# A change to a kernel

A Trainium2 kernel in Tile. Each change is traced through the code before it is run; then its result is given, and at the end why.

## The inputs

From the reference program:

~~~python
D_MODEL = 2048
BATCH = 1
SEQ = 512
DEPTH = 1
HEAD_DIM = 64
D_MIX = D_MODEL
SWA_HEADS = D_MIX // (2 * HEAD_DIM)
SWA_KV_HEADS = SWA_HEADS // 4
SB_HEADS = D_MIX // (2 * HEAD_DIM)
GQA_GROUP = SWA_HEADS // SWA_KV_HEADS
WINDOW = 128
BLOCK = 128
N_BUCKETS = 32
MAX_DISTANCE = 128
D_FF = 4 * D_MODEL
EPS = 1e-6
SWA_Q_W = SWA_HEADS * HEAD_DIM
SWA_KV_W = SWA_KV_HEADS * HEAD_DIM
SB_W = SB_HEADS * HEAD_DIM
D_IN = SWA_Q_W + 2 * SWA_KV_W + 3 * SB_W
D_CAT = SWA_Q_W + SB_W
kernel_name = "hymba_swa_sink_stickbreaking_sqrelu"
_drawn_inputs = setup_inputs
def setup_inputs(seed: int = 0) -> dict:
    key = jax.random.key(seed)
    ks = jax.random.split(key, 13)
    f32 = jnp.float32
    x = jax.random.normal(ks[0], (BATCH, SEQ, D_MODEL), f32)
    norm_attn_g = 1.0 + 0.02 * jax.random.normal(ks[1], (DEPTH, D_MODEL), f32)
    w_in = jax.random.normal(ks[2], (DEPTH, D_MODEL, D_IN), f32) * D_MODEL ** -0.5
    q_norm_g = 1.0 + 0.02 * jax.random.normal(ks[3], (DEPTH, HEAD_DIM), f32)
    k_norm_g = 1.0 + 0.02 * jax.random.normal(ks[4], (DEPTH, HEAD_DIM), f32)
    sinks = 0.5 * jax.random.normal(ks[5], (DEPTH, SWA_HEADS), f32)
    rel_bias = 0.5 * jax.random.normal(ks[6], (N_BUCKETS, SWA_HEADS), f32)
    swa_out_g = 1.0 + 0.02 * jax.random.normal(ks[7], (DEPTH, SWA_Q_W), f32)
    sb_out_g = 1.0 + 0.02 * jax.random.normal(ks[8], (DEPTH, SB_W), f32)
    w_out = jax.random.normal(ks[9], (DEPTH, D_CAT, D_MODEL), f32) * D_CAT ** -0.5
    norm_mlp_g = 1.0 + 0.02 * jax.random.normal(ks[10], (DEPTH, D_MODEL), f32)
    w_up = jax.random.normal(ks[11], (DEPTH, D_MODEL, D_FF), f32) * D_MODEL ** -0.5
    w_down = jax.random.normal(ks[12], (DEPTH, D_FF, D_MODEL), f32) * D_FF ** -0.5
    return {"x": x, "norm_attn_g": norm_attn_g, "w_in": w_in, "q_norm_g": q_norm_g,
            "k_norm_g": k_norm_g, "sinks": sinks, "rel_bias": rel_bias,
            "swa_out_g": swa_out_g, "sb_out_g": sb_out_g, "w_out": w_out,
            "norm_mlp_g": norm_mlp_g, "w_up": w_up, "w_down": w_down}
def setup_inputs(seed=0):
    import zlib
    import numpy as np
    out = dict(_drawn_inputs(seed))
    spreads = {}
    factors = {'q_norm_g': 4.68,
     'k_norm_g': 5.938,
     'sinks': 31.144,
     'swa_out_g': 76.833,
     'sb_out_g': 80.678,
     'norm_mlp_g': 14.3}
    for name, (base, spread) in spreads.items():
        noise = np.random.default_rng([zlib.crc32(name.encode()), seed]).standard_normal(out[name].shape)
        drawn = base * np.exp(spread * noise) if base else spread * noise
        out[name] = __import__('jax').numpy.asarray(drawn.astype(out[name].dtype))
    for name, factor in factors.items():
        out[name] = (out[name] * factor).astype(out[name].dtype)
    return out
~~~

## The kernel

This version passes the check below. Parts that the changes do not touch are left out, as marked.

~~~python
import math
from collections import deque
from contextlib import ExitStack
from functools import partial
import numpy as np
import concourse.bass as bass
import concourse.tile as tile
from concourse import mybir
from concourse._compat import with_exitstack
F32 = mybir.dt.float32
F32R = mybir.dt.float32r
AF = mybir.ActivationFunctionType
ALU = mybir.AluOpType
AX = mybir.AxisListType
PSUM = bass.MemoryType.PSUM
DRAM = bass.MemoryType.DRAM
P = 128
T = 512
NT = T // P
D = 2048
KD = D // P
DFF = 8192
DH = 64
NH = 16
NB = 32
QW, KVW, SBW = 1024, 256, 1024
O1, O2, O3, O4, O5 = QW, QW + KVW, QW + 2 * KVW, QW + 2 * KVW + SBW, QW + 2 * KVW + 2 * SBW
EPS = 1e-6
NEG = -1.0e30
RV = 384
LAG = 11
CHAIN = 3
LN_SCALE = 2.0 ** -44
def bias_select():
    max_exact = NB // 2
    d = np.arange(P)
    ratio = np.maximum(d, 1).astype(np.float32) / max_exact
    large = max_exact + (np.log(ratio) / math.log(128 / max_exact) * (NB - max_exact)).astype(np.int32)
    bucket = np.where(d < max_exact, d, np.minimum(large, NB - 1))
    e = np.zeros((NB + 1, RV), np.float32)
    for i in range(RV):
        dist = 255 - i
        if 0 <= dist < P:
            e[bucket[dist], i] = 1.0
        else:
            e[NB, i] = NEG
    return e
@with_exitstack
def hymba_layer(ctx: ExitStack, tc: tile.TileContext, x, norm_attn_g, w_in, q_norm_g, k_norm_g,
# ... lines 50 to 54 left out
    const = ctx.enter_context(tc.tile_pool(name="const", bufs=1))
    dram = ctx.enter_context(tc.tile_pool(name="dram", bufs=1, space=DRAM))
    wst = ctx.enter_context(tc.tile_pool(name="wst", bufs=4))
    whl = ctx.enter_context(tc.tile_pool(name="whl", bufs=4))
    sm = ctx.enter_context(tc.tile_pool(name="sm", bufs=4))
    pp = ctx.enter_context(tc.tile_pool(name="pp", bufs=4, space=PSUM))
    pa = ctx.enter_context(tc.tile_pool(name="pa", bufs=4, space=PSUM))
    odd, even, attn = ExitStack(), ExitStack(), ExitStack()
    big = {1: odd.enter_context(tc.tile_pool(name="big1", bufs=KD // 2)),
           0: even.enter_context(tc.tile_pool(name="big0", bufs=KD // 2))}
    edge = ctx.enter_context(tc.tile_pool(name="edge", bufs=1, side="right"))
    edge.tile([P, 120], F32, name="pad_right")
    once = attn.enter_context(tc.tile_pool(name="once", bufs=1, side="right"))
    qkp = attn.enter_context(tc.tile_pool(name="qkp", bufs=7, side="right"))
    vp = attn.enter_context(tc.tile_pool(name="vp", bufs=8, side="right"))
    wtp = attn.enter_context(tc.tile_pool(name="wtp", bufs=2, side="right"))
    wk = attn.enter_context(tc.tile_pool(name="wk", bufs=2, side="right"))
    def bank(name):
        return pa.tile([P, 512], F32, tag="pa", name=name)
    def split(st, hi, lo):
        cast = nc.scalar.copy(out=hi, in_=st)
        nc.vector.tensor_tensor(out=lo, in0=st, in1=hi.bitcast(F32), op=ALU.subtract)
        return cast
    def wchunk(load, name, perm=None):
        st = wst.tile([P, 2, 512], F32, tag="st", name=f"st_{name}")
        load(st)
        hi = whl.tile([P, 2, 512], F32R, tag="hi", name=f"hi_{name}")
        lo = whl.tile([P, 2, 512], F32R, tag="lo", name=f"lo_{name}")
        if perm is None:
            split(st, hi, lo)
        else:
# ... lines 86 to 90 left out
        return hi, lo
    last_in = [None]
    def cols(w, c0):
        v = w.rearrange("(k p) c -> p k c", p=P)
        def load(st, c):
            last_in[0] = nc.sync.dma_start(out=st, in_=v[:, 2 * c:2 * c + 2, c0:c0 + 512])
        return lambda c: partial(load, c=c)
    def mm3(ps, a, b, first, last):
        (ah, al), (bh, bl) = a, b
        nc.tensor.matmul(ps, ah, bh, start=first, stop=False)
        nc.tensor.matmul(ps, ah, bl, start=False, stop=False)
        nc.tensor.matmul(ps, al, bh, start=False, stop=last)
    ident = const.tile([P, P], F32, name="ident")
    nc.scalar.dma_start(out=ident, in_=eye)
    NG = 50
    gT = const.tile([P, NG], F32, name="gT")
    gin = wk.tile([16, P], F32, tag="wb", name="gin")
    nc.scalar.dma_start(out=gin, in_=norm_attn_g.rearrange("o (k p) -> (o k) p", p=P))
    xv = x.rearrange("(t p) c -> p t c", p=P)
    ss1 = const.tile([P, NT, 4], F32, name="ss1")
    hT = []
    kv_src = cols(w_in, O1)
    def xblock(n):
        xb = wtp.tile([P, NT, 512], F32, tag="wt", name=f"xb{n}")
        if n == 0:
            nc.sync.dma_start(out=xb[:, :, 0:256], in_=xv[:, :, 0:256])
            kv_parts.append(wchunk(kv_src(0), "kv0"))
            nc.sync.dma_start(out=xb[:, :, 256:512], in_=xv[:, :, 256:512])
        else:
            nc.sync.dma_start(out=xb, in_=xv[:, :, n * 512:(n + 1) * 512])
        return xb
    def xpose(n, xb):
        for kk in range(4):
            k = 4 * n + kk
            tr = bank(f"xt{k}")
            for t in range(NT):
                nc.tensor.transpose(tr[:, t * P:(t + 1) * P], xb[:, t, kk * P:(kk + 1) * P], ident)
            h = big[k % 2].tile([P, 2, T], F32R, tag="big", name=f"hT{k}")
            nc.scalar.mul(out=h[:, 0], in_=tr, mul=gT[:, k:k + 1])
            nc.vector.scalar_tensor_tensor(out=h[:, 1], in0=tr, scalar=gT[:, k:k + 1],
                                           in1=h[:, 0].bitcast(F32), op0=ALU.mult, op1=ALU.subtract)
            hT.append(h)
    def xsquares(n, xb):
        for t in range(NT):
            junk = wk.tile([P, 512], F32, tag="wd", name=f"jx{n}_{t}")
            nc.scalar.activation(out=junk, in_=xb[:, t], func=AF.Square, accum_out=ss1[:, t, n:n + 1])
    kv_parts = []
    gps = bank("gps")
    nc.tensor.transpose(gps[:, 0:16], gin, ident[0:16, 0:16])
    nc.vector.tensor_copy(out=gT[:, 0:16], in_=gps[:, 0:16])
    xbs = [xblock(0)]
    ps_kv = [pp.tile([P, 512], F32, tag="pp", name=f"ps_kv{m}") for m in range(4)]
    def kv_products(n, parts):
        for cc, (hi, lo) in enumerate(parts):
            for m in range(4):
                ms = slice(m * P, (m + 1) * P)
                for kk in range(2):
                    k = 4 * n + 2 * cc + kk
                    mm3(ps_kv[m], (hi[:, kk, ms], lo[:, kk, ms]), (hT[k][:, 0], hT[k][:, 1]), k == 0, k == KD - 1)
    for n in range(4):
        if n:
            kv_parts = [wchunk(kv_src(2 * n), f"kv{2 * n}")]
        if n + 1 < 4:
            xbs.append(xblock(n + 1))
        kv_parts.append(wchunk(kv_src(2 * n + 1), f"kv{2 * n + 1}"))
        xpose(n, xbs[n])
        if n + 1 < 4:
            kv_products(n, kv_parts)
        xsquares(n, xbs[n])
    graw = wk.tile([NG, P], F32, tag="wa", name="graw")
# ... lines 161 to 168 left out
    nc.tensor.transpose(gps2[:, 0:NG], graw, ident[0:NG, 0:NG])
    nc.vector.tensor_copy(out=gT[:, 16:NG], in_=gps2[:, 16:NG])
    nc.vector.tensor_scalar(out=gT[:, 48:49], in0=gT[:, 48:49], scalar1=0.125, scalar2=None, op0=ALU.mult)
    lnb = const.tile([P, 1], F32, name="lnb")
    nc.vector.memset(lnb, 0.5 * math.log(LN_SCALE))
    epsb = const.tile([P, 1], F32, name="epsb")
    nc.vector.memset(epsb, EPS * LN_SCALE)
    c15 = const.tile([P, 1], F32, name="c15")
    nc.vector.memset(c15, 1.5)
    ones2 = const.tile([P, 2], F32, name="ones2")
    nc.vector.memset(ones2, 1.0)
    bo32 = wk.tile([P, P], F32, tag="wb", name="bo32")
    nc.vector.memset(bo32, 0.0)
    for s in range(2):
        nc.vector.memset(bo32[s * DH:(s + 1) * DH, s * DH:(s + 1) * DH], 1.0 / DH)
    bo = const.tile([P, P], F32R, name="bo")
    nc.vector.tensor_copy(out=bo, in_=bo32)
    def rsqrt(ms, y, t1):
        nc.scalar.activation(out=y, in_=ms, func=AF.Ln, scale=LN_SCALE)
        nc.scalar.activation(out=y, in_=y, func=AF.Exp, scale=-0.5, bias=lnb)
        nc.scalar.square(out=t1, in_=y)
        nc.vector.tensor_tensor(out=t1, in0=ms, in1=t1, op=ALU.mult)
        nc.vector.tensor_scalar(out=t1, in0=t1, scalar1=-0.5, scalar2=1.5, op0=ALU.mult, op1=ALU.add)
        nc.vector.tensor_tensor(out=y, in0=y, in1=t1, op=ALU.mult)
    def rnorm(sums, n, r, name):
        ms = sm.tile([P, NT], F32, tag="ms", name=f"ms_{name}")
        t1 = sm.tile([P, NT], F32, tag="t1", name=f"t1_{name}")
        nc.vector.tensor_scalar(out=ms, in0=sums, scalar1=1.0 / n, scalar2=EPS, op0=ALU.mult, op1=ALU.add)
        rsqrt(ms, r, t1)
    def spread(r, dst, name):
        ps = bank(f"sp_{name}")
        for t in range(NT):
            nc.tensor.transpose(ps[:, t * P:(t + 1) * P], r[:, t:t + 1].broadcast_to([P, P]), ident)
        nc.vector.tensor_copy(out=dst, in_=ps)
    r1 = const.tile([P, NT], F32, name="r1")
    r1s = sm.tile([P, NT], F32, tag="rs", name="r1s")
    nc.vector.tensor_reduce(out=r1s, in_=ss1, axis=AX.X, op=ALU.add)
    rnorm(r1s, D, r1, "r1")
    rbc = once.tile([P, T], F32, name="rbc")
    spread(r1, rbc, "r1")
    kv_products(3, kv_parts)
    sel_sb = wk.tile([NB + 1, RV], F32, tag="wc", name="sel_sb")
    nc.scalar.dma_start(out=sel_sb, in_=sel)
    rb = const.tile([NB + 1, NH], F32, name="rb")
    nc.vector.memset(rb, 1.0)
    nc.scalar.dma_start(out=rb[0:NB], in_=rel_bias)
    sink = const.tile([P, NH], F32, name="sink")
# ... lines 216 to 218 left out
    rv = wk.tile([NH, RV], F32, tag="we", name="rv")
    nc.vector.tensor_copy(out=rv, in_=bps[0:NH, 0:RV])
    skew = dram.tile([NH, P, RV], F32, name="skew")
    nc.scalar.dma_start(out=skew, in_=rv.rearrange("h (o i) -> h o i", o=1).broadcast_to([NH, P, RV]))
    def bias_ap(h):
        a = skew[h]
        return bass.AP(tensor=a.tensor, offset=a.offset + P - 1, ap=[[RV - 1, P], [1, 2 * P]])
    chains, units, flight, clock = [], deque(), deque(), [0]
    def enqueue(pair_units):
        for u in pair_units:
            units.append((clock[0] + LAG, u))
    def pump():
        clock[0] += 1
        chains[:] = [g for g in chains if next(g, None) is not None]
        if clock[0] % 2:
            begun = bool(units) and units[0][0] <= clock[0]
            if begun:
                begin, end = units.popleft()[1]
                begin()
                flight.append(end)
            flight.append(None) if not begun and flight else None
        elif len(flight) > 1:
            end = flight.popleft()
            if flight[0] is None:
                flight.clear()
            end()
    def drain():
        while units or flight:
            pump()
    def group_T(src, name, evac, perm=None, after=None):
        ps, done = [pp.tile([P, 512], F32, tag="pp", name=f"ps_{name}{m}") for m in range(4)], []
        for c in range(KD // 2):
            hi, lo = wchunk(src(c), f"{name}{c}", perm)
            for m in range(4):
                ms = slice(m * P, (m + 1) * P)
                for kk in range(2):
                    k = 2 * c + kk
                    mm3(ps[m], (hi[:, kk, ms], lo[:, kk, ms]), (hT[k][:, 0], hT[k][:, 1]),
                        k == 0, k == KD - 1)
                if c == KD // 2 - 1:
                    done.append(evac(m, ps[m]))
                if m % 2:
                    pump()
# ... lines 262 to 264 left out
    def hilo(src, o):
        nc.scalar.copy(out=o[:, 0], in_=src)
        nc.gpsimd.tensor_tensor(out=o[:, 1], in0=src, in1=o[:, 0].bitcast(F32), op=ALU.subtract)
    def evacuated(ps, by, name):
        f = wk.tile([P, T], F32, tag="nf", bufs=4, name=f"f_{name}")
        nc.vector.scalar_tensor_tensor(out=f, in0=ps, scalar=by, in1=rbc, op0=ALU.mult, op1=ALU.mult)
        return f
    def normed(ps, gcol, name):
        qf = evacuated(ps, 1.0, name)
        o = qkp.tile([P, 2, T], F32R, tag="qk", name=f"hl_{name}")
        def chain():
            sq = wk.tile([P, T], F32, tag="wb", name=f"sq_{name}")
            nc.scalar.square(out=sq, in_=qf)
            sh = wk.tile([P, T], F32R, tag="wc", name=f"sh_{name}")
            nc.scalar.copy(out=sh, in_=sq)
            sl = wk.tile([P, T], F32R, tag="wd", name=f"sl_{name}")
            nc.vector.tensor_tensor(out=sl, in0=sq, in1=sh.bitcast(F32), op=ALU.subtract)
            for _ in range(CHAIN):
                yield True
            mp = bank(f"mp_{name}")
            nc.tensor.matmul(mp, bo, sh, start=True, stop=False)
            nc.tensor.matmul(mp, bo, sl, start=False, stop=True)
            y = wk.tile([P, T], F32, tag="wc", name=f"y_{name}")
            t1 = wk.tile([P, T], F32, tag="wd", name=f"qt_{name}")
            nc.scalar.activation(out=y, in_=mp, func=AF.Ln, scale=LN_SCALE, bias=epsb)
            nc.scalar.activation(out=y, in_=y, func=AF.Exp, scale=-0.5, bias=lnb)
            nc.scalar.square(out=t1, in_=y)
            nc.vector.scalar_tensor_tensor(out=t1, in0=mp, scalar=EPS, in1=t1, op0=ALU.add, op1=ALU.mult)
            nc.scalar.activation(out=t1, in_=t1, func=AF.Identity, scale=-0.5, bias=c15)
            nc.vector.scalar_tensor_tensor(out=qf, in0=qf, scalar=gT[:, gcol:gcol + 1], in1=y,
                                           op0=ALU.mult, op1=ALU.mult)
            nc.vector.tensor_tensor(out=qf, in0=qf, in1=t1, op=ALU.mult)
            hilo(qf, o)
        g = chain()
        next(g)
        chains.append(g)
        return o
    def scaled(ps, by, name):
        f = evacuated(ps, by, name)
        o = qkp.tile([P, 2, T], F32R, tag="qk", name=f"hl_{name}")
        hilo(f, o)
        return o
    oscr = dram.tile([2 * 8, P, T], F32, name="oscr")
    const.tile([P, 24], F32, name="pad_left")
    sm.tile([P, 32], F32, tag="pad", bufs=1, name="pad_small")
    S = [once.tile([P, T], F32, name=f"S{b}") for b in range(2)]
    def finish_o(av, branch, c, keep=False):
        if c == 0:
            nc.scalar.square(out=S[branch], in_=av)
        else:
            sq = wk.tile([P, T], F32, tag="we", name=f"osq{branch}_{c}")
            nc.scalar.square(out=sq, in_=av)
            nc.gpsimd.tensor_tensor(out=S[branch], in0=S[branch], in1=sq, op=ALU.add)
        if keep:
            return parts(av, branch, c)
        o = wk.tile([P, T], F32, tag="we", name=f"o{branch}_{c}")
        nc.scalar.copy(out=o, in_=av)
        nc.sync.dma_start(out=oscr[8 * branch + c], in_=o)
        return None
    def parts(src, branch, c):
        g = gT[:, 32 + 8 * branch + c:33 + 8 * branch + c]
        o = big[branch].tile([P, 2, T], F32R, tag="big", name=f"ohl{branch}_{c}")
        nc.scalar.mul(out=o[:, 0], in_=src, mul=g)
        nc.vector.scalar_tensor_tensor(out=o[:, 1], in0=src, scalar=g, in1=o[:, 0].bitcast(F32),
                                       op0=ALU.mult, op1=ALU.subtract)
        return o
    def fetch(branch, c):
        f = wk.tile([P, T], F32, tag="we", name=f"of{branch}_{c}")
        nc.sync.dma_start(out=f, in_=oscr[8 * branch + c])
        return parts(f, branch, c)
    def kv_evac(m, ps):
        if m < 2:
            return normed(ps, 49, f"k{m}")
        return evacuated(ps, 1.0, f"v{m}")
    kT0, kT1, vf0, vf1 = [kv_evac(m, ps_kv[m]) for m in range(4)]
    kT = [kT0, kT1]
    va = [vp.tile([P, KVW], F32, tag="v", name=f"va{t}") for t in range(NT)]
    def va_turn():
        yield True
        for t in range(NT):
            tr = bank(f"vt{t}")
            for m, f in enumerate((vf0, vf1)):
                nc.tensor.transpose(tr[:, m * P:(m + 1) * P], f[:, t * P:(t + 1) * P], ident)
            nc.vector.tensor_copy(out=va[t], in_=tr[:, 0:KVW])
    chains.append(va_turn())
    def swa_pair(g, m, q, turned):
        c = 4 * g + m
        k = kT[g]
        heads = (8 * g + m, 8 * g + m + 4)
        bias = []
        def load_bias():
            bias.append(wk.tile([P, 2, 2 * P], F32, tag="bias", bufs=4, name=f"bias{c}"))
            with tc.issue_after(last_in[0].ins):
                for s in range(2):
                    nc.sync.dma_start(out=bias[0][:, s], in_=bias_ap(heads[s]))
        prs_of = {}
        def scores(hf):
            sc = [bank(f"sc{c}_{hf}{s}") for s in range(2)]
            for nn in range(2):
                n = 2 * hf + nn
                k0 = max(n - 1, 0) * P
                o0 = nn * 256 if n else P
                for a, b in ((0, 0), (0, 1), (1, 0)):
                    for s in range(2):
                        rows = slice(s * DH, (s + 1) * DH)
                        nc.tensor.matmul(sc[s][:, o0:o0 + 256], q[rows, a, n * P:(n + 1) * P],
                                         k[rows, b, k0:k0 + 256],
                                         start=(a == 0 and b == 0), stop=(a == 1))
            return sc
        def softmax(hf, sc):
            prs = []
            bt = bias[0]
            for s in range(2):
                h = heads[s]
                pr = wk.tile([P, 2, 256], F32, tag=("wa", "wb")[s], name=f"pr{c}_{hf}{s}")
                scv = sc[s].rearrange("p (n k) -> p n k", n=2)
                if hf == 0:
                    nc.gpsimd.memset(pr[:, 0, 0:P], NEG)
                    nc.vector.tensor_tensor(out=pr[:, 0, P:], in0=scv[:, 0, P:], in1=bt[:, s, P:], op=ALU.add)
                    nc.vector.tensor_tensor(out=pr[:, 1], in0=scv[:, 1], in1=bt[:, s], op=ALU.add)
                else:
                    nc.vector.tensor_tensor(out=pr, in0=scv,
                                            in1=bt[:, s:s + 1].broadcast_to([P, 2, 256]), op=ALU.add)
                mx = sm.tile([P, 2], F32, tag="mx", name=f"mx{c}_{hf}{s}")
                nc.vector.tensor_reduce(out=mx, in_=pr, axis=AX.X, op=ALU.max)
                nm = sm.tile([P, 2], F32, tag="nm", name=f"nm{c}_{hf}{s}")
                nc.vector.tensor_scalar(out=nm, in0=mx, scalar1=sink[:, h:h + 1], scalar2=-1.0,
                                        op0=ALU.max, op1=ALU.mult)
                den = sm.tile([P, 2], F32, tag="den", name=f"den{c}_{hf}{s}")
                es = sm.tile([P, 2], F32, tag="es", name=f"es{c}_{hf}{s}")
                for nn in range(2):
                    nc.scalar.activation(out=pr[:, nn], in_=pr[:, nn], func=AF.Exp, bias=nm[:, nn:nn + 1],
                                         accum_out=den[:, nn:nn + 1])
                nc.scalar.activation(out=es, in_=nm, func=AF.Exp, bias=sink[:, h:h + 1])
                nc.vector.tensor_tensor(out=den, in0=den, in1=es, op=ALU.add)
                nc.vector.reciprocal(out=den, in_=den)
                for nn in range(2):
                    nc.gpsimd.tensor_scalar(out=pr[:, nn], in0=pr[:, nn], scalar1=den[:, nn:nn + 1],
                                            scalar2=1.0, op0=ALU.mult, op1=ALU.mult)
                prs.append(pr)
            return prs
        def turn(hf, prs):
            b0 = 1 if hf == 0 else 0
            f0 = 0 if hf == 0 else 3 * P
            for s in range(2):
                tr = bank(f"ptr{c}_{hf}{s}")
                prf = prs[s].rearrange("p n k -> p (n k)")
                for b in range(b0, 4):
                    nc.tensor.transpose(tr[:, b * P:(b + 1) * P], prf[:, b * P:(b + 1) * P], ident)
                nc.vector.tensor_copy(out=turned[m][:, s, f0:f0 + (4 - b0) * P], in_=tr[:, b0 * P:])
        def begin(hf):
            if hf == 0:
                load_bias()
            prs_of[hf] = softmax(hf, scores(hf))
        def end(hf):
            if hf == 0:
                turned[m] = wtp.tile([P, 2, 7 * P], F32, tag="wt", name=f"pt{c}")
            turn(hf, prs_of.pop(hf))
            if hf == 0 or m % 2 == 0:
                return
            for s in range(2):
                kv = slice((2 * g + s) * DH, (2 * g + s + 1) * DH)
                av = bank(f"av{c}_{s}")
                for j in (0, 2, 1, 3):
                    n = min(256, T - j * P)
                    for r in range(2):
                        nc.tensor.matmul(av[r * DH:(r + 1) * DH, j * P:j * P + n], va[j][:, kv],
                                         turned[m - 1 + r][:, s, j * 256:j * 256 + n],
                                         start=(j == 0), stop=(j == 3))
                finish_o(av, 0, 4 * g + 2 * s + m // 2)
        return [(partial(begin, hf), partial(end, hf)) for hf in range(2)]
    qperm = (lambda st: st.rearrange("p (s m d) -> p m s d", s=2, m=4, d=DH),
             lambda st: st.rearrange("p (m s d) -> p m s d", s=2, m=4, d=DH))
    for g in range(2):
        qs = group_T(cols(w_in, 512 * g), f"qa{g}_", lambda m, ps, g=g: normed(ps, 48, f"q{g}{m}"), perm=qperm)
        turned = {}
        for m in range(4):
            enqueue(swa_pair(g, m, qs[m], turned))
    def v_group(o):
        ps = [pp.tile([P, 512], F32, tag="pp", name=f"ps_v{o}{t}") for t in range(NT)]
        src = cols(w_in, O5 + 512 * o)
        vs = []
        for c in range(KD // 2):
            hi, lo = wchunk(src(c), f"v{o}_{c}")
            for t in range(NT):
# ... lines 450 to 453 left out
                if c == KD // 2 - 1:
                    v = vp.tile([P, 512], F32, tag="v", name=f"v{o}_{t}")
                    nc.scalar.mul(out=v, in_=ps[t], mul=r1[:, t:t + 1])
                    vs.append(v)
                if t % 2:
                    pump()
        return vs
    def sb_pair(c, q, k, vs, keep):
        wt, ws_of = [], {}
        def scores(i):
            wn = max((i + 1) * P, 256)
            sc = [bank(f"z{c}_{i}{s}") for s in range(2)]
            for a, b in ((0, 0), (0, 1), (1, 0)):
                for s in range(2):
                    rows = slice(s * DH, (s + 1) * DH)
                    nc.tensor.matmul(sc[s][:, 0:wn], q[rows, a, i * P:(i + 1) * P], k[rows, b, 0:wn],
                                     start=(a == 0 and b == 0), stop=(a == 1))
            return sc
        def weights(i, sc):
            w = (i + 1) * P
            dg = slice(i * P, (i + 1) * P)
            ws = []
            for s in range(2):
                z = sc[s][:, 0:w]
                a = wk.tile([P, 512], F32, tag=("wa", "wc")[s], name=f"a{c}_{i}{s}")[:, 0:w]
                b = wk.tile([P, 512], F32, tag=("wb", "wd")[s], name=f"b{c}_{i}{s}")[:, 0:w]
                nc.scalar.activation(out=a, in_=z, func=AF.Abs)
                nc.scalar.activation(out=a, in_=a, func=AF.Exp, scale=-1.0)
                nc.scalar.activation(out=a, in_=a, func=AF.Ln, bias=1.0)
                nc.vector.scalar_tensor_tensor(out=b, in0=z, scalar=0.0, in1=a, op0=ALU.max, op1=ALU.add)
                nc.gpsimd.affine_select(out=b[:, dg], in_=b[:, dg], pattern=[[-1, P]], compare_op=ALU.is_gt,
                                        fill=0.0, base=0, channel_multiplier=1)
                nc.vector.tensor_tensor_scan(out=a[:, ::-1], data0=ones2[:, 0:1].broadcast_to([P, w]),
                                             data1=b[:, ::-1], initial=0.0, op0=ALU.mult, op1=ALU.add)
                nc.vector.tensor_tensor(out=b, in0=z, in1=a, op=ALU.subtract)
                nc.gpsimd.affine_select(out=b[:, dg], in_=b[:, dg], pattern=[[-1, P]], compare_op=ALU.is_gt,
                                        fill=NEG, base=0, channel_multiplier=1)
                nc.scalar.activation(out=b, in_=b, func=AF.Exp)
                ws.append(b)
            return ws
        def turn(i, ws):
            w = (i + 1) * P
            for s in range(2):
                tr = bank(f"wtr{c}_{i}{s}")
                for j in range(i + 1):
                    nc.tensor.transpose(tr[:, j * P:(j + 1) * P], ws[s][:, j * P:(j + 1) * P], ident)
                nc.vector.tensor_copy(out=wt[s][:, 0:i + 1, i * P:w],
                                      in_=tr[:, 0:w].rearrange("p (j q) -> p j q", q=P))
        def begin(i):
            ws_of[i] = weights(i, scores(i))
        def end(i):
            if i == 0:
                wt.extend(wtp.tile([P, 4, 512], F32, tag="wt", name=f"wt{c}_{s}") for s in range(2))
            turn(i, ws_of.pop(i))
            if i < 3:
                return
            av = bank(f"bv{c}")
            cc = c % 4
            for j in range(4):
                for s in range(2):
                    nc.tensor.matmul(av[s * DH:(s + 1) * DH, j * P:],
                                     vs[j][:, (2 * cc + s) * DH:(2 * cc + s + 1) * DH],
                                     wt[s][:, j, j * P:], start=(j == 0), stop=(j == 3))
            o = finish_o(av, 1, c, keep)
            if o is not None:
                ohl[1, c] = o
        return [(partial(begin, i), partial(end, i)) for i in range(4)]
    ohl = {}
    def fetch_a(c):
        if c:
            ohl[0, c - 1] = fetch(0, c - 1)
    qkv = w_in[:, O3:O5].rearrange("(k p) (s c) -> p k s c", p=P, s=2)
    for o in range(2):
        vs = v_group(o)
        for hq in range(2):
            qd = 2 * o + hq
            def src(c, qd=qd):
                def load(st):
                    for kk in range(2):
                        nc.sync.dma_start(out=st[:, kk].rearrange("p (s c) -> p s c", s=2),
                                          in_=qkv[:, 2 * c + kk, :, qd * 256:(qd + 1) * 256])
                return load
            q0, q1, k0, k1 = group_T(src, f"qk{qd}_",
                                     lambda m, ps, qd=qd: scaled(ps, 0.125 if m < 2 else 1.0, f"b{qd}{m}"),
                                     after=fetch_a if qd == 3 else None)
            for pr, (q, k) in enumerate(((q0, k0), (q1, k1))):
                c = 2 * qd + pr
                enqueue(sb_pair(c, q, k, vs, keep=(qd == 3)))
    def branch_scale(b):
        ps = bank(f"rs{b}")
        for t in range(NT):
            nc.tensor.matmul(ps[:, 2 * t:2 * t + 2], S[b][:, t * P:(t + 1) * P], ones2, start=True, stop=True)
        r = const.tile([P, NT], F32, name=f"rb{b}")
        rnorm(ps[:, 0:2 * NT].rearrange("p (t o) -> p t o", o=2)[:, :, 0], QW, r, f"b{b}")
        return r
    wo = w_out.rearrange("(k p) n -> p k n", p=P)
    ascr = dram.tile([4, P, NT, 512], F32, name="ascr")
    def out_group(b, n, evac, ahead=None, between=None, within=None):
        ps = [pp.tile([P, 512], F32, tag="pp", name=f"ps_o{b}{n}{t}") for t in range(NT)]
        for c2 in range(4):
            def load(st, c2=c2):
                nc.sync.dma_start(out=st, in_=wo[:, 8 * b + 2 * c2:8 * b + 2 * c2 + 2, n * 512:(n + 1) * 512])
            hi, lo = wchunk(load, f"o{b}{n}{c2}")
            if ahead:
                ahead(c2)
            for t in range(NT):
                ts = slice(t * P, (t + 1) * P)
# ... lines 561 to 566 left out
                if t % 2:
                    pump()
                if within and (c2, t) == (1, 1):
                    within()
            if between and c2 in (1, 2):
                between(c2 - 1)
    def fetch_two(b):
        def ahead(c2):
            for c in (2 * c2, 2 * c2 + 1):
                if (b, c) not in ohl:
                    ohl[b, c] = fetch(b, c)
        return ahead
    rs, xs_of = {}, {}
    def evac_a(n, t, ps):
        xs = xs_of.pop(t)
        nc.vector.scalar_tensor_tensor(out=xs, in0=ps, scalar=rs[0][:, t:t + 1], in1=xs, op0=ALU.mult, op1=ALU.add)
        nc.sync.dma_start(out=ascr[n, :, t], in_=xs)
    def ahead_a(n, fetching):
        def ahead(c2):
            if fetching:
                fetching(c2)
            if c2 == 2:
                for t in range(NT):
                    xs_of[t] = wk.tile([P, 512], F32, tag="bias", bufs=4, name=f"xs{n}{t}")
                    nc.sync.dma_start(out=xs_of[t], in_=xv[:, t, n * 512:(n + 1) * 512])
        return ahead
    def scale_a():
        rs[0] = branch_scale(0)
    for n in range(4):
        out_group(0, n, evac_a, within=scale_a if n == 0 else None, ahead=ahead_a(n, fetch_two(0) if n == 0 else fetch_two(1) if n == 3 else None))
    drain()
    even.close()
    HP = T // 2
    KP = KD // 2
    G = DFF // 256
    x2scr = dram.tile([4, P, NT, 512], F32, name="x2scr")
    ss2 = const.tile([P, NT, 4], F32, name="ss2")
    rp = const.tile([P, NT], F32, name="rp")
# ... lines 605 to 608 left out
    def begin_b(c2):
        if c2 == 1:
            rs[1] = branch_scale(1)
            attn.close()
            for k in range(6):
                hp[k] = mlp.enter_context(tc.tile_pool(name=f"h2_{k}", bufs=1, side="right"))
            pools["sp"] = mlp.enter_context(tc.tile_pool(name="sp", bufs=2, side="right"))
            pools["xw"] = tail.enter_context(tc.tile_pool(name="xw", bufs=4, side="right"))
    h2 = {}
    xts = {}
    def evac_b(n, t, ps):
        xt = pools["xw"].tile([P, 512], F32, tag="xt", name=f"x2_{n}{t}")
# ... lines 621 to 623 left out
        xs = pools["xw"].tile([P, 512], F32, tag="xs", bufs=5, name=f"xs2_{n}{t}")
        nc.scalar.activation(out=xs, in_=xt, func=AF.Square, accum_out=ss2[:, t, n:n + 1])
        xts[n, t] = xt, xs
        if n == 0:
            if t < NT - 1:
                return
            ms = sm.tile([P, NT], F32, tag="ms", name="ms_rp")
# ... lines 631 to 638 left out
    def turn_x2(n, kk, banks):
        k = 2 * n + kk
        hq = (pools["aba"] if k == KP - 1 else pools["xw"]).tile([P, 8, HP], F32, tag="a" if k == KP - 1 else "hq",
                                                                 bufs=1, name=f"hq{k}")
        trs, gains = [], [gT[:, 16 + 2 * k + r:17 + 2 * k + r] for r in range(2)]
        for r in range(2):
            tr = banks.tile([P, 512], F32, tag="pa" if banks is pa else "pp", name=f"x2t{k}{r}")
            c0 = (2 * kk + r) * P
            for t in range(NT):
                nc.tensor.transpose(tr[:, t * P:(t + 1) * P], xts[n, t][:, c0:c0 + P], ident)
            trs.append(tr.rearrange("p (b t) -> p b t", b=2))
            nc.scalar.mul(out=hq[:, 1:3] if r else hq[:, 0::7], in_=trs[r], mul=gains[r])
        hi = hp[k].tile([P, 7, HP], F32R, name=f"h2h{k}", tag=f"h{k}")
        lo = hp[k].tile([P, 7, HP], F32R, name=f"h2l{k}", tag=f"l{k}")
# ... lines 653 to 657 left out
    wu = w_up.rearrange("(k p) c -> p k c", p=P)
    raws, sums, parts_u, last_sum = {}, {}, {}, [None]
    def u_load(i):
        if i < G * KP // 2:
            g, c = divmod(i, KP // 2)
            st = wst.tile([P, 4, 256], F32, tag="st", name=f"st_u{i}")
            nc.sync.dma_start(out=st, in_=wu[:, 4 * c:4 * c + 4, g * 256:(g + 1) * 256])
            raws[i] = st.rearrange("p (a k) (r c) -> p a (k r) c", a=2, r=2)
    def u_sums(i):
        if i < G * KP // 2:
            w = raws[i]
            s_ = pools["sp"].tile([P, 2, 4, P], F32, tag="s", name=f"s_u{i}")
            for o, a, b, op in ((s_[:, :, 0], w[:, :, 0], w[:, :, 2], ALU.add),
                                (s_[:, :, 2], w[:, :, 1], w[:, :, 0], ALU.subtract),
                                (s_[:, :, 1], s_[:, :, 0], w[:, :, 1], ALU.subtract),
                                (s_[:, :, 3], w[:, :, 3], s_[:, :, 1], ALU.subtract)):
                last_sum[0] = nc.gpsimd.tensor_tensor(out=o, in0=a, in1=b, op=op)
            sums[i] = s_
    def u_split(i):
        if i < G * KP:
            w = raws[i // 2][:, i % 2]
            hi = whl.tile([P, 7, P], F32R, tag="hi", name=f"hi_u{i}")
            lo = whl.tile([P, 7, P], F32R, tag="lo", name=f"lo_u{i}")
            parts_u[i] = hi, lo
            s_ = sums[i // 2][:, i % 2]
            split(w[:, 1:4], hi[:, 0:3], lo[:, 0:3])
            split(s_, hi[:, 3:7], lo[:, 3:7])
    U_PRODUCTS = ((0, 0, 0, 0), (2, 1, 1, 0), (1, 6, 3, 1), (3, 3, 2, 0), (5, 5, 2, 1), (4, 4, 1, 1), (6, 2, 3, 0))
    def u_products(i, ps):
        g, k = divmod(i, KP)
        (wh, wl), (hh, hl) = parts_u.pop(i), h2[k]
        begun = set()
        for a, b, n, half in U_PRODUCTS:
            o = ps[n][:, half * HP:(half + 1) * HP]
            first = k == 0 and n not in begun
            begun.add(n)
            nc.tensor.matmul(o, wh[:, a], hh[:, b], start=first, stop=False, skip_group_check=True)
            nc.tensor.matmul(o, wh[:, a], hl[:, b], start=False, stop=False, skip_group_check=True)
            nc.tensor.matmul(o, wl[:, a], hh[:, b], start=False, stop=(k == KP - 1), skip_group_check=True)
    ac = [dram.tile([7, P, 2, 4, HP], F32, name=f"ac{c}") for c in range(G // 4)]
    def u_finish(g, ps, ew):
        w, x_, y, z = [b.rearrange("p (h t) -> p h t", h=2) for b in ps]
        p1 = ew.tile([P, HP], F32, tag="p1", name=f"p1_{g}")
        e = ew.tile([P, 5, HP], F32, tag="e", name=f"e{g}")
        u = ew.tile([P, 2, HP], F32, tag="u", name=f"u{g}")
# ... lines 703 to 723 left out
        ah = ew.tile([P, 7, HP], F32R, tag="ah", name=f"ah{g}")
        al = ew.tile([P, 7, HP], F32R, tag="al", name=f"al{g}")
# ... lines 726 to 735 left out
    def u_step(i, ps, finishing):
        if i % 2 == 0:
            u_load(i // 2 + 4)
            u_sums(i // 2 + 2)
        u_split(i + 2)
        u_products(i, ps)
        if finishing is not None:
            next(finishing, None)
    def u_begin(c2):
        if c2 == 3:
            for i in range(4):
                u_load(i)
            u_sums(0)
            u_split(0)
            u_sums(1)
    for n in range(4):
        out_group(1, n, evac_b, ahead={0: begin_b, 3: u_begin}.get(n),
                  between=None if n == 0 else lambda kk, n=n: turn_x2(n - 1, kk, pa))
    u_split(1)
    odd.close()
    rwa = ctx.enter_context(tc.tile_pool(name="rwa", bufs=2))
    aba = pools["aba"] = ctx.enter_context(tc.tile_pool(name="aba", bufs=1))
    hp[6] = hp[7] = ctx.enter_context(tc.tile_pool(name="h67", bufs=1))
    def u_banks(g):
        pool, tag = ((pa, "pa"), (pp, "pp"))[g % 2]
        return [pool.tile([P, 512], F32, tag=tag, name=f"ps_u{g}{m}") for m in range(4)]
    ps = u_banks(0)
    for i in range(KP):
        if i in (1, 2):
            turn_x2(3, i - 1, pp)
        u_step(i, ps, None)
    q2 = const.tile([P, NT], F32, name="q2")
    t2 = const.tile([P, NT], F32, name="t2")
    nc.vector.tensor_reduce(out=q2, in_=ss2, axis=AX.X, op=ALU.add)
    nc.vector.tensor_scalar(out=t2, in0=q2, scalar1=1.0 / D, scalar2=EPS, op0=ALU.mult, op1=ALU.add)
    for _ in range(2):
# ... lines 772 to 775 left out
    ew = left.enter_context(tc.tile_pool(name="ew", bufs=1))
    NC = G // 4
    wd = w_down.rearrange("(g r p) n -> r p g n", r=2, p=P)
    raw, tsum, act, parts_d = {}, {}, {}, {}
    last_cast = [None]
    def d_products(cj):
        if cj:
            return (("P1", 0, "B11", 0, False), ("P5", 3, "T1", 2, False), ("P7", 5, "T3", 3, False),
                    ("P6", 4, "T2", 1, False), ("P2", 1, "B21", 0, True), ("P3", 6, "B22", 2, True),
                    ("P4", 2, "T4", 3, True))
        return (("P1", 0, "B11", 0, False), ("P3", 6, "B22", 1, False), ("P2", 1, "B21", 0, True),
                ("P5", 3, "T1", 2, False), ("P7", 5, "T3", 3, False), ("P6", 4, "T2", 1, False),
                ("P4", 2, "T4", 3, True))
    ORDER = [p[1] for p in d_products(1)]
    def d_load(cj, r):
        if cj < 2 * NC:
            c, j = divmod(cj, 2)
            for h in range(2):
                pool = rwa if (4 * cj + 2 * r + h) % 6 < 2 else rwb
                st = pool.tile([P, 2, 1024], F32, tag="rw", name=f"st_d{cj}{r}{h}")
                nc.sync.dma_start(out=st, in_=wd[1 - r, :, 4 * c + 2 * h:4 * c + 2 * h + 2,
                                                 j * 1024:(j + 1) * 1024])
                for n in range(2):
                    raw[cj, f"B{r + 1}{n + 1}", h] = st[:, :, n * 512:(n + 1) * 512]
    def d_act(c, i):
        if c < NC:
            if (c, i) not in act:
                act[c, i] = (aba if i == ORDER[0] else abb).tile([P, 2, 4, HP], F32R, tag="a", name=f"ad{c}{i}")
            nc.sync.dma_start(out=act[c, i].bitcast(F32), in_=ac[c][i])
    def d_sum(cj, name):
        if cj < 2 * NC:
            a, b = {"T1": ("B12", "B11"), "T2": ("B22", "T1"), "T3": ("B22", "B12"), "T4": ("B21", "T2")}[name]
            for h in range(2):
                pool, tag = (t3, "t3") if name == "T3" else (wst, "st")
                o = pool.tile([P, 2, 512], F32, tag=tag, name=f"{name}_{cj}{h}")
                nc.gpsimd.tensor_tensor(out=o, in0=raw[cj, a, h], in1=raw[cj, b, h], op=ALU.subtract)
                raw[cj, name, h] = o
    def d_split(q):
        if q < 14 * NC and (q, 0) not in parts_d:
            cj, s = divmod(q, 7)
            for h in range(2):
                hi = whl.tile([P, 2, 512], F32R, tag="hi", name=f"hi_d{q}{h}")
                lo = whl.tile([P, 2, 512], F32R, tag="lo", name=f"lo_d{q}{h}")
                last_cast[0] = split(raw[cj, d_products(cj)[s][2], h], hi, lo)
                parts_d[q, h] = hi, lo
    def d_take(q, banks):
        cj, s = divmod(q, 7)
        c, j = divmod(cj, 2)
        name, _, _, b, _ = d_products(cj)[s]
        last = c == NC - 1
        def column(n, tt, i):
            return 2 * j + n, 2 * i + tt
        def done(o, n, t):
            nc.sync.dma_start(out=out[t * P:(t + 1) * P, n * 512:(n + 1) * 512], in_=o)
        def onto(o, n, t):
            xt = x2p.tile([P, 512], F32, tag="x2", name=f"x2r{n}{t}")
            nc.sync.dma_start(out=xt, in_=x2scr[n, :, t])
            nc.vector.scalar_tensor_tensor(out=o, in0=xt, scalar=t2[:, t:t + 1], in1=o, op0=ALU.mult, op1=ALU.add)
        target = {"P1": "U2", "P6": "U2", "P5": "C22", "P7": "C22", "P2": "C11", "P3": "C12", "P4": "C21"}[name]
        n_, i_ = {"U2": (0, 0), "C22": (1, 1), "C11": (0, 0), "C12": (1, 0), "C21": (0, 1)}[target]
        for tt in range(2):
            o, ps = sums_d[target, j, tt], banks[b][tt]
            n, t = column(n_, tt, i_)
            if c == 0 and name not in ("P7", "P6"):
                nc.scalar.copy(out=o, in_=ps)
                if cj == 0 and name == "P5":
                    o = sums_d["C12", 0, tt]
                    nc.vector.tensor_tensor(out=o, in0=o, in1=ps, op=ALU.add)
            elif last and (name == "P2" or j and name in ("P3", "P4")):
                nc.vector.scalar_tensor_tensor(out=o, in0=ps, scalar=q2[:, t:t + 1], in1=o,
                                               op0=ALU.mult, op1=ALU.add)
# ... lines 847 to 853 left out
        for tt in range(2):
            if name == "P1":
                o = sums_d["C11", j, tt]
                nc.scalar.mul(out=o, in_=o, mul=q2[:, tt:tt + 1])
            if name == "P6" and j:
                d_last("C21", 1, tt, nc.gpsimd)
        if name == "P6" and j:
            for target in ("C12", "C22"):
                for tt in range(2):
                    d_last(target, 1, tt, nc.gpsimd, last_cast[0])
    def d_last(target, j, tt, by, behind=None):
        n_, i_ = {"C22": (1, 1), "C12": (1, 0), "C21": (0, 1)}[target]
        o, n, t = sums_d[target, j, tt], 2 * j + n_, 2 * i_ + tt
        by.tensor_tensor(out=o, in0=o, in1=sums_d["U2", j, tt], op=ALU.add)
        with tc.issue_after(behind.ins) if behind is not None else ExitStack():
            nc.scalar.mul(out=o, in_=o, mul=q2[:, t:t + 1])
        if not j or target == "C22":
            nc.sync.dma_start(out=out[t * P:(t + 1) * P, n * 512:(n + 1) * 512], in_=o)
    for g in range(1, G):
        finishing = u_finish(g - 1, ps, ew)
        ps = u_banks(g)
        for k in range(KP):
            if g == G - 1:
                if k == 1:
                    d_load(0, 0)
                    d_act(0, ORDER[0])
                elif k == 6:
                    d_split(0)
            u_step(g * KP + k, ps, finishing)
    finishing = u_finish(G - 1, ps, ew)
    mlp.close()
    rwb = ctx.enter_context(tc.tile_pool(name="rwb", bufs=4, side="right", reuse_waits="tile"))
    t3 = ctx.enter_context(tc.tile_pool(name="t3", bufs=2, side="right", reuse_waits="tile"))
    abb = ctx.enter_context(tc.tile_pool(name="abb", bufs=6, side="right", reuse_waits="tile"))
    sums_d = {}
    acc0 = [hp[6].tile([P, 3, 512], F32, tag=tag, name=f"acc_{tag}") for tag in ("h6", "l6", "h7", "l7")]
    for i, n in enumerate(("U2", "C12", "C22", "C11", "C21")):
        for tt in range(2):
            sums_d[n, 0, tt] = acc0[(2 * i + tt) // 3][:, (2 * i + tt) % 3]
    before = None
    for cj in range(2 * NC):
        c, j = divmod(cj, 2)
        if cj == 0:
            d_load(0, 1)
            for i in ORDER[1:]:
                act[0, i] = abb.tile([P, 2, 4, HP], F32R, tag="a", name=f"ad0{i}")
# ... lines 900 to 902 left out
        for s, (name, ai, _, b, more) in enumerate(d_products(cj)):
            q = 7 * cj + s
            late = cj == 0
            if cj == 0 and s == 0:
                with tc.issue_after(last_sum[0].ins):
                    d_sum(cj, "T1")
            if s == 0:
                d_load(cj + 1, 0)
            if s == late:
                d_sum(cj, "T3")
            elif s == 1 + late:
                d_sum(cj, "T2")
            elif s == 3 + late:
                d_sum(cj, "T4")
            elif s == 5:
                d_sum(cj + 1, "T1")
            if s == 2:
                d_load(cj + 1, 1)
            if j == 1 and s:
                d_act(c + 1, ORDER[s - 1])
            elif j == 0 and c and s == 0:
                d_act(c, ORDER[6])
            d_split(q + 1)
            if cj == 2 * NC - 1 and s == 4:
                d_split(q + 2)
            if before is not None:
                d_take(*before)
            if cj == 2 * NC - 1 and s >= 5:
                for target in (("C22", "C12"), ("C21",))[s - 5]:
                    for tt in range(2):
                        d_last(target, 0, tt, nc.vector)
            if q < 2:
                for _ in range((4, 3)[q]):
                    next(finishing, None)
            if not more:
                pool, tag = ((pa, "pa"), (pp, "pp"))[b // 2]
                banks[b] = [pool.tile([P, 512], F32, tag=tag, name=f"ps_d{q}{tt}") for tt in range(2)]
            a = act[c, ai]
            at_end = q == 14 * NC - 1
            for h, tt in sorted(((h, tt) for h in range(2) for tt in range(2)), key=lambda x: x[::-1] if at_end else x):
# ... lines 943 to 945 left out
                for kk in range(2):
                    al, ar = a[:, 0, 2 * h + kk, ts], a[:, 1, 2 * h + kk, ts]
                    first, end = h == 0 and kk == 0 and not more, h == 1 and kk == 1
                    nc.tensor.matmul(o, al, bh[:, kk], start=first, stop=False, skip_group_check=True)
                    nc.tensor.matmul(o, al, bl[:, kk], start=False, stop=False, skip_group_check=True)
                    nc.tensor.matmul(o, ar, bh[:, kk], start=False, stop=end, skip_group_check=True)
            before = q, banks
            if q == 2:
# ... lines 954 to 956 left out
                acc = ctx.enter_context(tc.tile_pool(name="acc", bufs=1, reuse_waits="tile"))
                x2p = ctx.enter_context(tc.tile_pool(name="x2p", bufs=4, reuse_waits="tile"))
                sums_d |= {(n, 1, tt): acc.tile([P, 512], F32, name=f"{n}_1{tt}")
                           for n in ("U2", "C22", "C11", "C12", "C21") for tt in range(2)}
    d_take(*before)
_INS = ['x', 'norm_attn_g', 'w_in', 'q_norm_g', 'k_norm_g', 'sinks', 'rel_bias', 'swa_out_g', 'sb_out_g',
        'w_out', 'norm_mlp_g', 'w_up', 'w_down']
def kernel(**inputs):
# ... lines 965 to 971 left out
    for name, a in given.items():
        arrays[f"in_{name}"] = a
        args.append(nc.dram_tensor(f"in_{name}", a.shape, mybir.dt.from_np(a.dtype), kind="ExternalInput").ap())
    args.append(nc.dram_tensor("out_0", (1, T, D), F32, kind="ExternalOutput").ap())
# ... lines 976 to 980 left out
~~~

## The check

Each version is built for the chip and then run in the instruction-level simulator with its race detector on. The run must end, and the outputs must be finite and agree with the reference within bounds. A version can fail by a data race, a semaphore race, a deadlock, NaN or inf, wrong values, a read of memory that it has not written, or a refusal by the build. The simulator fills memory that was never written with NaN and refuses most reads of bytes that still belong to an earlier tile. Tile gives a tile its slot at its first write; tiles of one tag take their slots in the order in which the code first writes them, while other ready work may be reordered; a deadlock over slots is found when the kernel is built.

## Change 1, to the kernel above

~~~diff
--- before.py
+++ after.py
@@ -104,7 +104,7 @@
     nc.scalar.dma_start(out=ident, in_=eye)
     NG = 50
     gT = const.tile([P, NG], F32, name="gT")
-    gin = wk.tile([16, P], F32, tag="wb", name="gin")
+    gin = wk.tile([16, P], F32, tag="wb", bufs=3, name="gin")
     nc.scalar.dma_start(out=gin, in_=norm_attn_g.rearrange("o (k p) -> (o k) p", p=P))
     xv = x.rearrange("(t p) c -> p t c", p=P)
     ss1 = const.tile([P, NT, 4], F32, name="ss1")
@@ -132,7 +132,7 @@
             hT.append(h)
     def xsquares(n, xb):
         for t in range(NT):
-            junk = wk.tile([P, 512], F32, tag="wd", name=f"jx{n}_{t}")
+            junk = wk.tile([P, 512], F32, tag="wd", bufs=3, name=f"jx{n}_{t}")
             nc.scalar.activation(out=junk, in_=xb[:, t], func=AF.Square, accum_out=ss1[:, t, n:n + 1])
     kv_parts = []
     gps = bank("gps")
@@ -177,7 +177,7 @@
     nc.vector.memset(c15, 1.5)
     ones2 = const.tile([P, 2], F32, name="ones2")
     nc.vector.memset(ones2, 1.0)
-    bo32 = wk.tile([P, P], F32, tag="wb", name="bo32")
+    bo32 = wk.tile([P, P], F32, tag="wb", bufs=3, name="bo32")
     nc.vector.memset(bo32, 0.0)
     for s in range(2):
         nc.vector.memset(bo32[s * DH:(s + 1) * DH, s * DH:(s + 1) * DH], 1.0 / DH)
@@ -233,15 +233,16 @@
         if clock[0] % 2:
             begun = bool(units) and units[0][0] <= clock[0]
             if begun:
-                begin, end = units.popleft()[1]
+                begin, end, ahead = units.popleft()[1]
                 begin()
-                flight.append(end)
+                flight.append((ahead, end))
             flight.append(None) if not begun and flight else None
-        elif len(flight) > 1:
+        elif flight and len(flight) > (flight[0] or (0,))[0]:
             end = flight.popleft()
-            if flight[0] is None:
+            if flight and all(f is None for f in flight):
                 flight.clear()
-            end()
+            if end:
+                end[1]()
     def drain():
         while units or flight:
             pump()
@@ -273,11 +274,11 @@
         qf = evacuated(ps, 1.0, name)
         o = qkp.tile([P, 2, T], F32R, tag="qk", name=f"hl_{name}")
         def chain():
-            sq = wk.tile([P, T], F32, tag="wb", name=f"sq_{name}")
+            sq = wk.tile([P, T], F32, tag="wb", bufs=3, name=f"sq_{name}")
             nc.scalar.square(out=sq, in_=qf)
             sh = wk.tile([P, T], F32R, tag="wc", name=f"sh_{name}")
             nc.scalar.copy(out=sh, in_=sq)
-            sl = wk.tile([P, T], F32R, tag="wd", name=f"sl_{name}")
+            sl = wk.tile([P, T], F32R, tag="wd", bufs=3, name=f"sl_{name}")
             nc.vector.tensor_tensor(out=sl, in0=sq, in1=sh.bitcast(F32), op=ALU.subtract)
             for _ in range(CHAIN):
                 yield True
@@ -285,7 +286,7 @@
             nc.tensor.matmul(mp, bo, sh, start=True, stop=False)
             nc.tensor.matmul(mp, bo, sl, start=False, stop=True)
             y = wk.tile([P, T], F32, tag="wc", name=f"y_{name}")
-            t1 = wk.tile([P, T], F32, tag="wd", name=f"qt_{name}")
+            t1 = wk.tile([P, T], F32, tag="wd", bufs=3, name=f"qt_{name}")
             nc.scalar.activation(out=y, in_=mp, func=AF.Ln, scale=LN_SCALE, bias=epsb)
             nc.scalar.activation(out=y, in_=y, func=AF.Exp, scale=-0.5, bias=lnb)
             nc.scalar.square(out=t1, in_=y)
@@ -376,7 +377,7 @@
             bt = bias[0]
             for s in range(2):
                 h = heads[s]
-                pr = wk.tile([P, 2, 256], F32, tag=("wa", "wb")[s], name=f"pr{c}_{hf}{s}")
+                pr = wk.tile([P, 2, 256], F32, tag=("wa", "wb")[s], bufs=2 + s, name=f"pr{c}_{hf}{s}")
                 scv = sc[s].rearrange("p (n k) -> p n k", n=2)
                 if hf == 0:
                     nc.gpsimd.memset(pr[:, 0, 0:P], NEG)
@@ -432,7 +433,7 @@
                                          turned[m - 1 + r][:, s, j * 256:j * 256 + n],
                                          start=(j == 0), stop=(j == 3))
                 finish_o(av, 0, 4 * g + 2 * s + m // 2)
-        return [(partial(begin, hf), partial(end, hf)) for hf in range(2)]
+        return [(partial(begin, hf), partial(end, hf), 1) for hf in range(2)]
     qperm = (lambda st: st.rearrange("p (s m d) -> p m s d", s=2, m=4, d=DH),
              lambda st: st.rearrange("p (m s d) -> p m s d", s=2, m=4, d=DH))
     for g in range(2):
@@ -476,7 +477,7 @@
             for s in range(2):
                 z = sc[s][:, 0:w]
                 a = wk.tile([P, 512], F32, tag=("wa", "wc")[s], name=f"a{c}_{i}{s}")[:, 0:w]
-                b = wk.tile([P, 512], F32, tag=("wb", "wd")[s], name=f"b{c}_{i}{s}")[:, 0:w]
+                b = wk.tile([P, 512], F32, tag=("wb", "wd")[s], bufs=3, name=f"b{c}_{i}{s}")[:, 0:w]
                 nc.scalar.activation(out=a, in_=z, func=AF.Abs)
                 nc.scalar.activation(out=a, in_=a, func=AF.Exp, scale=-1.0)
                 nc.scalar.activation(out=a, in_=a, func=AF.Ln, bias=1.0)
@@ -517,7 +518,7 @@
             o = finish_o(av, 1, c, keep)
             if o is not None:
                 ohl[1, c] = o
-        return [(partial(begin, i), partial(end, i)) for i in range(4)]
+        return [(partial(begin, i), partial(end, i), 2) for i in range(4)]
     ohl = {}
     def fetch_a(c):
         if c:
~~~

### Trace

**Step 1. Hunks in order.**
- `gin`: tag "wb" in `wk` gets `bufs=3`.
- `junk`: tag "wd" gets `bufs=3`.
- `bo32`: "wb", `bufs=3`.
- `pump`: a unit is now `(begin, end, ahead)`; `flight` holds `(ahead, end)` or None; the end condition and the clearing of `flight` are altered.
- `sq` ("wb"), `sl` and `t1` ("wd"): `bufs=3`.
- `pr`: `bufs=2 + s`, so "wa" 2 and "wb" 3.
- `swa_pair` returns `ahead` 1.
- `b` in `weights`: "wb"/"wd", `bufs=3`.
- `sb_pair` returns `ahead` 2.

**Step 2. Do all users of a tag agree on its count?** Printed users of "wb" are `gin`, `bo32`, `sq`, `pr` with s=1, and `b` with s=0. All say 3. "wd" is used by `junk`, `sl`, `qt` and `b` with s=1: all 3. "wa" keeps 2 (`graw`, `pr` s=0, `a` s=0), as does "wc". Lines 161-168 and 216-218 are left out, so a hidden user cannot be checked; no printed one disagrees.

**Step 3. Space.** Two more 2048-byte slots give 4096 bytes per partition. Attention phase, in bytes:
- Left: `wst` 4·4096 = 16384; `whl` 2·4·4096 = 32768; `big` 16·4096 = 65536; printed constants with 32-byte padding about 1920; `sm` 7·4·32+128 = 1024. Sum 117632.
- Right: edge 480; `once` 6144; `qkp` 28672; `vp` 16384; `wtp` 16384; `wk` was 5·4096+8192+8192 = 36864 and is now 40960. Sum 109024.

Total 226656, previously 222560. The Trainium skill's SBUF page gives 224 KiB active, 229376 bytes, and about 208 KiB after descriptor scratch. The passing code already exceeds 212992 in this phase, so that reserve is not fully taken here. The last phase of the passing code also holds more: left 52096 + `rwa` 16384 + `aba` 8192 + `h67` 28672 + `acc` 20480 + `x2p` 8192 = 134016; right 480 + 32768 + 8192 + 49152 = 90592; total 224608. The new total is 2048 above that and 2720 below the active size. It fits the active size; a smaller builder limit between the two numbers cannot be excluded.

**Step 4. Does the new `pump` unpack and index correctly?** `begin, end, ahead = units.popleft()[1]` matches both returned lists. For a None head, `(flight[0] or (0,))[0]` is 0, and `if end:` guards the call. A tuple head gives 1 or 2. With [(2,e)] and no more units, odd pumps append None until the length is 3; the next even pump pops e, clears the Nones and calls it. `drain` therefore terminates.

**Step 5. Clock by hand.** `group_T` pumps at m=1,3 for eight c: 16 pumps. `v_group`: 16. `out_group`: 8. LAG is 11.
- qa0 covers 1-16; its 8 units begin 27, 29, ..., 41. qa1 covers 17-32; its units begin 43, ..., 57.
- The last swa unit: 59 appends None, 60 ends it, as before.
- qk0 ends at 64: pairs 0,1 begin 75, ..., 89. qk1 ends at 80: pairs 2,3 begin 91, ..., 105. qk2 ends at 112: pairs 4,5 begin 123, ..., 137. qk3 ends at 128: pairs 6,7 begin 139, ..., 153.

Begins do not move. A stick-breaking unit begun at b now ends at b+5 instead of b+3. Swa ends are unmoved, and the two kinds do not meet in `flight` (60 against 75).

**Step 6. Are three `b` tiles per tag enough?** At 75, 77 and 79 the tiles of i=0,1,2 are written, none yet turned. At 80 `turn(0)` reads the first. At 81 the fourth `b` is written, into the slot that those transposes release. Middle, 91: ends at 84, 86, 88 and 90 retired the units begun 79 to 85; live are 87 and 89 plus 91, so three. Last, 153: live 149, 151, 153. Each wait points at earlier code, so no slot cycle arises. `a` is dead after `nc.vector.tensor_tensor(out=b, in0=z, in1=a, op=ALU.subtract)` inside its own begin, so two slots still serve.

**Step 7. PSUM banks.** "pa" has four. Code order near 80: z(79) two, wtr(75) two, z(81) two. z(81) waits for banks of z(79), whose last read is the subtract of the preceding begin, or of wtr(75). `turn(75)` reads tiles finished earlier. No bank is held across from begin to end, so the extra distance adds no held bank.

**Step 8. `wt` slots.** `wtp` has two, written at a pair's end(0) and read by the matmuls of end(3). Ends stay first in, first out, so pair c+1's end(0) follows pair c's end(3) in code. The begins that run between them touch no `wt`. Pair 0's two tiles replace `pt` tiles whose last read is at 60 or before.

**Step 9. `qk` and `v` tiles held longer?** q and k are read only in `scores`, inside begin, so their release is unmoved. At 80 the eighth `qk` tile may need pair 0's scores at 81; that z waits only on the weights of 79 or the turn of 75, which are earlier code, and `b` of 79 has a free third slot. `vs` is read in end(3), now two pumps later. `vp` has 8: group 1's v tiles take the slots of `va`, last read at 60, while group 0's four stay.

**Step 10. Does a later end break `ohl`?** `fetch_two(1)` runs in `out_group(0, 3, ...)` and fetches `oscr[8+c]` when `(b, c) not in ohl`. Pairs 6 and 7 have `keep`, so oscr rows 14 and 15 are never written; a fetch of them would read unwritten DRAM. That group covers 153-160: c2=0 pumps 153,154; c2=1 155,156; c2=2 157,158; c2=3 159,160. Pair 7's last unit: 153 begin, 155 None, 157 None, 158 end. `ahead(3)`, which asks for c=6,7, comes after 158 and before 159. `ohl[1, c] = o` has therefore run for 7, and at 150 for 6. It holds with no pump to spare. Lines 561-566 are left out, but the pump call follows them as printed.

**Step 11. Other fetched rows.** Pair 5 begins its last unit at 137 and ends at 142; `ahead(2)` asks for c=4,5 after 156. Pairs 0-3 are done by 110. Branch 0 is done at 60, before `fetch_a` in qk3. `big1` receives eight ohl tiles into eight slots, the odd hT being last read at 128; pair 7's tile merely comes after c=4,5 now.

**Step 12. `S[1]`.** Its last add is at 158; `branch_scale(1)` is after `drain()`. `attn.close()` follows that, with `flight` empty.

**Step 13. The chains.** At qa0's end q0..q3 write `sl` four times over three slots; the fourth waits for chain 0's matmul, `qt` for later ones. "wc" is unchanged at two. A third slot only drops waits, and no chain overlaps stick-breaking (finished well before 75). Arithmetic and operand engines are unaltered.

**Step 14. Weighing.** No fault was found. The riskiest access is the use of pair 7's kept tile, closed by `ohl[1, c] = o` running in pump 158, just before `ahead(3)`. The remaining doubt is the 2720-byte margin of space. A pass is forecast.

Verdict before the run: it passes the check (chance of passing: 85 in 100).

### Result

The version passed the check.

## Why change 1 passed

A near version deadlocked:

~~~text
DeadlockException: Deadlock detected!
Tile bias5_2222 (needed by I-2223, InstDMACopy from kernel.py::360) is waiting for a slot of tag 'bias' of pool 'wk' (bufs=4); all of that tag's slots are held by bias1_1370, bias2_1626, bias3_1832, bias4_2010.
Tile pr1_10_1526 (needed by I-1527, InstTensorTensor from kernel.py::387) is waiting for a slot of tag 'wb' of pool 'wk' (bufs=3); all of that tag's slots are held by pr0_10_1290, pr1_00_1387, sq_q13_1445.
Tile sl_q13_1449 (needed by I-1450, InstTensorTensor from kernel.py::282) is waiting for a slot of tag 'wd' of pool 'wk' (bufs=3); all of that tag's slots are held by pr0_11_1305, pr1_01_1404, sl_q12_1434.
[cut]
~~~

From that version to this one:

~~~diff
--- before.py
+++ after.py
@@ -31,5 +31,4 @@
 LAG = 11
 CHAIN = 3
-DEEP = 2
 LN_SCALE = 2.0 ** -44
 def bias_select():
@@ -235,13 +234,14 @@
             begun = bool(units) and units[0][0] <= clock[0]
             if begun:
-                begin, end = units.popleft()[1]
+                begin, end, ahead = units.popleft()[1]
                 begin()
-                flight.append(end)
+                flight.append((ahead, end))
             flight.append(None) if not begun and flight else None
-        elif len(flight) > DEEP:
+        elif flight and len(flight) > (flight[0] or (0,))[0]:
             end = flight.popleft()
-            if flight[0] is None:
+            if flight and all(f is None for f in flight):
                 flight.clear()
-            end()
+            if end:
+                end[1]()
     def drain():
         while units or flight:
@@ -378,5 +378,5 @@
             for s in range(2):
                 h = heads[s]
-                pr = wk.tile([P, 2, 256], F32, tag=("wb", "wd")[s], bufs=3, name=f"pr{c}_{hf}{s}")
+                pr = wk.tile([P, 2, 256], F32, tag=("wa", "wb")[s], bufs=2 + s, name=f"pr{c}_{hf}{s}")
                 scv = sc[s].rearrange("p (n k) -> p n k", n=2)
                 if hf == 0:
@@ -434,5 +434,5 @@
                                          start=(j == 0), stop=(j == 3))
                 finish_o(av, 0, 4 * g + 2 * s + m // 2)
-        return [(partial(begin, hf), partial(end, hf)) for hf in range(2)]
+        return [(partial(begin, hf), partial(end, hf), 1) for hf in range(2)]
     qperm = (lambda st: st.rearrange("p (s m d) -> p m s d", s=2, m=4, d=DH),
              lambda st: st.rearrange("p (m s d) -> p m s d", s=2, m=4, d=DH))
@@ -519,5 +519,5 @@
             if o is not None:
                 ohl[1, c] = o
-        return [(partial(begin, i), partial(end, i)) for i in range(4)]
+        return [(partial(begin, i), partial(end, i), 2) for i in range(4)]
     ohl = {}
     def fetch_a(c):
~~~

The place most likely to break is where the second q group's chains meet the first windowed-attention units. `sq_q13` and `sl_q13` are written before pump 32, between the begins at 31 and 33.

The near version used `elif len(flight) > DEEP:` for every unit and put `pr` in `("wb", "wd")`. The unit begun at 29 then ended at 34, so the message shows `pr0_10`, `pr1_00` and `sq_q13` filling "wb", and `pr0_11`, `pr1_01` and `sl_q12` filling "wd". `sl_q13` waits on "wd", which holds back the last read of `sq_q13`; `pr1_10` waits on "wb".

The message is cut; the likely rest of the cycle is that `sl_q12` and `pr0_11` need PSUM banks queued behind `mp_q10`, whose release needs `qt_q10`, which follows `sl_q13` in "wd".

This version returns `1` from `swa_pair`, so 29's unit ends at 32, and `tag=("wa", "wb")[s], bufs=2 + s` keeps every `pr` out of "wd". There `sl_q13` waits only for `sl_q10`, freed by `mp_q10`. Only stick-breaking returns `2`, where no chain runs and three `b` slots cover three live units.

The deciding rule, that one tag's tiles are first written in code order, is stated under "The check"; the held slots come from the message.

On a chip. No chip run of this version is shown, and a pass in the simulator leaves that open.

The trace in hindsight. Steps 5 and 6 decided it: windowed-attention ends stay put, and three `b` tiles cover the longer distance. Recounted, the begins (27 to 57, 75 to 153), the ends at 142, 150 and 158, and the 226656-byte total agree with the code. 

The gap is step 13: it follows the chains at qa0's end, before any unit begins, and never the chains at pumps 31 to 34 beside the units begun at 29 to 33, where the near version died. Its "A third slot only drops waits" holds because `pr` keeps its tags and the windowed-attention ends do not move.

Steps 2 and 10 leaned on left-out lines. The pass settles step 3's space doubt and step 10's pump-158 order.

To carry over. When a software pipeline is deepened, list for each shared tag every tile live between a unit's begin and its later end, including those of other generators pumped in that window, and check that the next first write in tag order does not need a slot whose release itself waits, directly or through other waits, for that write.
